# A change to a kernel

A Trainium2 kernel in raw Bass. Each change is traced through the code before it is run; then its result is given, and at the end why.

## The inputs

From the reference program:

~~~python
D_MODEL = 1024
BATCH = 1
SEQ = 512
DEPTH = 2
CHUNK = 64
Q_BLOCK = 128
N_MIXERS = 2
SB_HEADS = 16
SB_HEAD_DIM = D_MODEL // SB_HEADS
DIFF_HEADS = 8
DIFF_HEAD_DIM = D_MODEL // (2 * DIFF_HEADS)
DIFF_V_DIM = 2 * DIFF_HEAD_DIM
ROPE_THETA = 500000.0
ROT_DIM = DIFF_HEAD_DIM // 4
D_FF = -(-8 * D_MODEL // (3 * 256)) * 256
EPS = 1e-6
NEG_INF = -1e30
N_SB = (DEPTH + 1) // 2
N_DIFF = DEPTH // 2
DEPTH_2 = 1
NORM_EPS = 1e-6
POOL_WINDOWS = (2, 4, 8, 16)
POOL_GROUPS = 4
POOL_WIDTH = D_MODEL // 2
POOL_GROUP_DIM = POOL_WIDTH // POOL_GROUPS
ATTN_HEADS = 8
ATTN_HEAD_DIM = 64
ATTN_WIDTH = ATTN_HEADS * ATTN_HEAD_DIM
SSD_HEAD_DIM = 64
SSD_WIDTH = D_MODEL
SSD_HEADS = SSD_WIDTH // SSD_HEAD_DIM
SSD_GROUPS = 2
SSD_STATE = 128
SSD_CONV = 4
SSD_CHUNK = 128
SSD_CONV_CH = SSD_WIDTH + 2 * SSD_GROUPS * SSD_STATE
N_BRANCH = 3
FFN_DIM = 2816
FFN_CONV = 3
IN_TOTAL = sum(IN_SPLITS)
_drawn_inputs = setup_inputs
def setup_inputs(seed=0):
    out = dict(first_inputs(seed))
    for name, value in second_inputs(seed + 1).items():
        if name != "x":
            out[name + "_2"] = value
    return out
def setup_inputs(seed=0):
    import zlib
    import numpy as np
    out = dict(_drawn_inputs(seed))
    spreads = {}
    factors = {'q_norm': 4.804,
     'k_norm': 4.826,
     'lambda_k1': 175.104,
     'lambda_q2': 6.997,
     'lambda_k2': 8.0,
     'sub_norm': 4.884,
     'norm_mix_2': 4.574,
     'ssd_conv_b_2': 6.147,
     'ssd_norm_2': 23.5,
     'norm_ffn_2': 6.045,
     'ffn_conv_b_2': 6.19,
     'norm_final_2': 25.535,
     'lambda_q1': 64.0,
     'ssd_d_2': 64.0,
     'pool_scale_2': 2.715}
    for name, (base, spread) in spreads.items():
        noise = np.random.default_rng([zlib.crc32(name.encode()), seed]).standard_normal(out[name].shape)
        drawn = base * np.exp(spread * noise) if base else spread * noise
        out[name] = jnp.asarray(drawn.astype(out[name].dtype))
    for name, factor in factors.items():
        out[name] = (out[name] * factor).astype(out[name].dtype)
    return out
~~~

## The kernel

This version passes the check below. Parts that the changes do not touch are left out, as marked.

~~~python
import numpy as np
import concourse.bass as bass
from concourse import mybir
from contextlib import ExitStack
P = 128
SEQ = 512
DM = 1024
KT = DM // P
DFF = 2816
FT = DFF // P
NB = SEQ // P
HIDE = -float(2 ** 100)
# ... lines 13 to 17 left out
CREDIT = 2
TABLES = ["ident", "ones", "ones64"]
EXACT = ["neg_from", "neg_before", "keep_ssd", "pick"]
MASKS = ["ident", "hide_sb", "hide_diff", "hide_causal"]
# ... lines 22 to 25 left out
T_SIGN = T_HALF_PI + 1
T_EXACT = T_SIGN + 1
# ... lines 28 to 62 left out
R_ANORM, R_FNORM, R_MNORM, R_FNORM2, R_FINAL = 0, 16, 32, 40, 48
R_PSCALE, R_SCW, R_SCB, R_SNORM = 56, 60, 108, 120
R_FCW, R_FCB, R_QN, R_KN, R_SUB = 128, 260, 304, 305, 306
R_ALL = 307
class At:
    def __init__(self, first, reg=None, step=0):
        self.first, self.reg, self.step = first, reg, step
    def __add__(self, k):
        return At(self.first + k, self.reg, self.step)
    def of(self, times, plus=0):
        k = times * self.first + plus
        return k if self.reg is None else self.reg * (times * self.step) + k
    @property
    def slot(self):
        return self.first % 2
    def half(self):
        return At(self.first // 2, self.reg, self.step // 2)
    def ds(self, size=1):
        return bass.ds(self.of(size), size)
    def ds_from(self, first):
        return bass.ds(self.of(1, first), 1)
    def scale(self, m):
        return At(self.first * m, self.reg, self.step * m)
class Steps:
    def __init__(self, eng, sem, start):
        self.eng, self.sem, self.start, self.n = eng, sem, start, 0
# ... lines 89 to 103 left out
def three_blocks(nc, tables, x, positions, attn_norm, w_in, w_out, q_norm, k_norm, lambda_q1, lambda_k1,
# ... lines 105 to 116 left out
    R_INIT, R_WO, R_DN = 0, [8, 24, 40], [16, 32, 48]
    G_AFTER_WO, G_AFTER_DN = [R_FNORM, R_FNORM + 8, R_FNORM2], [R_ANORM + 8, R_MNORM, R_FINAL]
    ctx = ExitStack()
    with ctx:
        def sem(name):
            return ctx.enter_context(nc.semaphore(name))
# ... lines 123 to 127 left out
        xT = fixed("xT", [P, KT, SEQ])
        h_hi_at = top[0]
        h_hi = fixed("h_hi", [P, KT, SEQ], f32r)
        h_lo = fixed("h_lo", [P, KT, SEQ], f32r)
# ... lines 132 to 134 left out
        tab = fixed("tab", [P, T_EXACT])
        exact = fixed("exact", [P, len(EXACT) * P], f32r)
        masks = fixed("masks", [P, len(MASKS) * P], bf16)
        vec = fixed("vec", [P, R_ALL + 1])
        rsB = fixed("rsB", [P, SEQ])
        sq = fixed("sq", [P, SEQ])
        sq_sum = fixed("sq_sum", [P, SEQ])
# ... lines 142 to 148 left out
        def place(at):
            at = [arena0 + at]
            def new(name, shape, dt=f32):
                t = nc.alloc_sbuf_tensor_at(name, shape, dt, offset=at[0])
                at[0] += 4 * int(np.prod(shape[1:])) + 31 & ~31
                assert at[0] <= nc.sbuf_usable_end, (name, at[0], nc.sbuf_usable_end)
                return t
            return new
        new = place(0)
        x_tok = new("x_tok", [P, NB, DM])
# ... lines 159 to 165 stand in the diff
        qb = [new(f"qb{s}", [P, SEQ]) for s in range(2)]
        kb = [new(f"kb{s}", [P, SEQ]) for s in range(2)]
        vf = new("vf", [P, SEQ])
# ... lines 169 to 172 left out
        soft_t = new("soft_t", [P, 2, sum(SPAN)])
        soft = new("soft", [P, 2, sum(SPAN)])
        soft_hi = new("soft_hi", [P, 2, sum(SPAN)], f32r)
        soft_lo = new("soft_lo", [P, 2, sum(SPAN)], f32r)
        wgt = new("wgt", [P, 2, sum(SPAN)])
        new = place(mix0)
# ... lines 179 to 187 left out
        new = place(0)
# ... lines 189 to 191 left out
        new = place(48 * 1024)
        y_raw = new("y_raw", [P, KT, SEQ])
        new = place(64 * 1024)
        pad = [new(f"pad{s}", [P, 16 + SEQ]) for s in range(3)]
        pdev, pout = new("pdev", [P, SEQ]), new("pout", [P, SEQ])
        new = place(64 * 1024)
# ... lines 198 to 203 left out
        new = place(32 * 1024)
        fprobT = new("fprobT", [P, 2, NB, SEQ])
        new = place(64 * 1024)
# ... lines 207 to 217 left out
        new = place(32 * 1024)
# ... lines 219 to 222 left out
        new = place(91 * 1024)
        fd_z, fd_l = new("fd_z", [48, SEQ]), new("fd_l", [48, SEQ])
        fd_0, fd_c = new("fd_0", [48, SEQ]), new("fd_c", [48, SEQ])
        new = place(103 * 1024)
        grs = [new(f"grs{g}", [P, SEQ]) for g in range(2)]
        new = place(107 * 1024)
        c_fox, c_ssd = new("c_fox", [P, SEQ], f32r), new("c_ssd", [P, SEQ], f32r)
        new = place(109 * 1024)
        w7_hi = [new(f"w7_hi{f}", [P, P], f32r) for f in range(2)]
        w7_lo = [new(f"w7_lo{f}", [P, P], f32r) for f in range(2)]
        new = place(111 * 1024)
        dtT = new("dtT", [P, 2, NB, 16])
        cT = new("cT", [P, NB, 16])
        new = place(64 * 1024)
# ... lines 237 to 239 left out
        new = place(107 * 1024)
        g_sig.append(new("g_sig1", [P, SEQ]))
        m_sum = new("m_sum", [P, SEQ])
        new = place(88 * 1024)
        out_tok = new("out_tok", [P, NB, DM])
        new = place(105 * 1024)
        rs_tok = new("rs_tok", [P, NB])
        new = place(96 * 1024)
        cpad = [new(f"cpad{s}", [P, 2 + SEQ]) for s in range(2)]
        cout = [new(f"cout{s}", [P, SEQ]) for s in range(2)]
        new = place(0)
# ... lines 251 to 257 left out
        S2 = [ctx.enter_context(nc.psum_tensor(f"S{s}", [P, 2, SEQ], f32)) for s in range(2)]
        S = [S2[s // 2][:, s % 2, :] for s in range(4)]
        ob = ctx.enter_context(nc.psum_tensor("ob", [P, SEQ], f32))
        misc = ctx.enter_context(nc.psum_tensor("misc", [P, SEQ], f32))
        second_half = (ob, lin[(V_DN[2] + KT - 2) % 2], lin[(V_DN[2] + KT - 1) % 2], misc)
        def table(name):
            n = TABLES.index(name)
            return tab[:, n * P:(n + 1) * P]
        def table_r(name):
            n = EXACT.index(name)
            return exact[:, n * P:(n + 1) * P]
# ... lines 269 to 278 stand in the diff
        lin_done = sem("lin_done")
        evac = sem("evac")
# ... lines 281 to 287 stand in the diff
        stored = sem("stored")
        sp_turn = sem("sp_turn")
        sb_z, sb_soft_t, sb_soft, sb_exp_in = sem("sb_z"), sem("sb_soft_t"), sem("sb_soft"), sem("sb_exp_in")
# ... lines 291 to 308 left out
        exact_done = sem("exact_done")
# ... lines 310 to 318 left out
        def _(sp):
            N_SETUP = [0]
            def setup(dst, src, to=setup_in):
                sp.dma_start(dst, src).then_inc(to, 16)
                N_SETUP[0] += 1
            def load(u, w, col, kt0=0, kts=KT):
                sp.wait_ge(lo_ready, u.of(1, 1))
                if kts == 4:
# ... lines 327 to 337 stand in the diff
                             (R_FINAL, 8, norm_final_2.rearrange("(k p) -> k p", p=P)),
                             (R_PSCALE, 4, pool_scale_2.rearrange("l (k p) -> (l k) p", p=P)),
                             (R_SCW, 48, ssd_conv_w_2[0].rearrange("j (k p) -> (j k) p", p=P)),
                             (R_SCB, 12, ssd_conv_b_2.rearrange("l (k p) -> (l k) p", p=P)),
                             (R_SNORM, 8, ssd_norm_2.rearrange("l (k p) -> (l k) p", p=P))):
                setup(rows[0][r0:r0 + n, :], v, rows_in)
            fcw = ffn_conv_w_2[0].rearrange("j (k p) -> (j k) p", p=P)
            setup(rows[1][:, :], fcw[0:P, :], rows_in)
            setup(rows[2][0:4, :], fcw[P:P + 4, :], rows_in)
            setup(rows[2][4:48, :], ffn_conv_b_2.rearrange("l (k p) -> (l k) p", p=P), rows_in)
            for half in range(2):
# ... lines 349 to 360 stand in the diff
            setup(cols[32:48, C_A:C_A + 1], ssd_a_log_2[0].rearrange("(h o) -> h o", o=1))
            setup(skip[:, :], ssd_d_2[0].partition_broadcast(P))
            assert N_SETUP[0] == ROWS_IN + SETUPS
            def qkv(layer, pairs, w, u0, cols):
                def one(n, last=None, loaded=0):
                    for j, c in enumerate(cols[loaded:], loaded):
                        load(n.scale(3) + (u0 + j), w, n.of(P, c))
# ... lines 368 to 370 left out
                by_two(sp, pairs, one, 0 if u0 else 2)
# ... lines 372 to 391 left out
            if until == 3:
# ... lines 393 to 396 left out
                sp.wait_ge(lo_ready, u.of(1, 1))
                for c, x0, n, s_in in ((0, X_F, 8, fd_in), (32, X_DT, 16, raw_in[u.slot])):
                    sp.dma_start(raw[u.slot][:, :, c:c + n], kview(w2)[:, :, x0:x0 + n]).then_inc(s_in, 16)
# ... lines 400 to 413 left out
                for b in range(NB):
                    sp.wait_ge(fin_first, b + 1)
                    sp.wait_ge(fin_second, b + 1)
                    sp.dma_start(out[0, P * b:P * b + P, :], out_tok[:, b, :]).then_inc(stored, 16)
                sp.wait_ge(stored, 64)
                return
            sp.wait_ge(resid, 3 * (R_DN[until - 1] + 8))
            sp.dma_start(out.rearrange("o (k p) t -> p (o k) t", p=P), xT[:, :, :]).then_inc(stored, 16)
            sp.wait_ge(stored, 16)
        @block.scalar
        def _(act):
            act.sem_inc(sq_ready, CREDIT)
            act.sem_inc(sb_w, CREDIT)
            act.sem_inc(df_ors, CREDIT)
            def hi(u):
                act.wait_ge(raw_in[u.slot], u.half().of(16, 16))
                act.wait_ge(lin_done, u.of(1, 1))
                act.activation(w_hi[u.slot][:, :, :], raw[u.slot][:, :, :], ACT.Copy).then_inc(hi_ready, 1)
            def squares(v, r):
                act.wait_ge(evac, v.of(1, 1 + CREDIT))
                act.wait_ge(sq_sums, r.of(1, 2))
                act.activation(sq[:, :], xt[r.slot][:, :], ACT.Square).then_inc(sq_ready, 1)
            def token_scale(n, u=None):
                if u is not None:
                    hi(At(u + 1))
                if n:
                    act.wait_ge(ss_done, n)
                act.activation(rsB[:, :], misc[:, :], ACT.Ln, scale=1.0 / DM, bias=eps_col).then_inc(rs_ready, 1)
                act.wait_ge(rs_ready, 2 * n + 1)
                act.activation(rsB[:, :], rsB[:, :], ACT.Exp, scale=-0.5).then_inc(rs_ready, 1)
            def rotary_and_exps():
# ... lines 445 to 452 left out
                act.activation(lam_sum[:, :], lam_sum[:, :], ACT.Exp).then_inc(prep_act, 1)
                act.activation(cols[32:48, C_A:C_A + 1], cols[32:48, C_A:C_A + 1], ACT.Exp).then_inc(prep_act, 1)
            def stick_breaking(u0):
                def soften(n, g):
# ... lines 457 to 461 left out
                    act.activation(soft_j, soft_j, ACT.Exp, scale=-1.0).then_inc(sb_soft_t, 1)
                    act.wait_ge(sb_soft_t, t.of(3, 2))
                    act.activation(soft_j, soft_j, ACT.Ln, bias=1.0).then_inc(sb_soft_t, 1)
                def weights(n, g):
                    t, j = n.scale(4) + g, NB - 1 - g
                    act.wait_ge(sb_exp_in, t.of(1, 1))
                    act.activation(wgt[:, :, OFF[j]:OFF[j] + SPAN[j]], S2[g % 2][:, :, 0:SPAN[j]], ACT.Exp).then_inc(sb_w, 1)
# ... lines 469 to 493 left out
            def differential(u0, v0):
                def exps(n, i):
                    N = P * (i + 1)
                    act.wait_ge(df_max, n.of(12, 3 * i + 3))
                    for m in range(2):
                        act.activation(prob[i % 2][m][:, 0:N], S[2 * (i % 2) + m][:, 0:N], ACT.Exp,
                                       bias=dmax[:, i % 2, m:m + 1], scale=q_inv[n.slot][:, i, m:m + 1], accum_out=dsum[:, i % 2, m:m + 1]).then_inc(df_p, 1)
# ... lines 501 to 608 left out
            def decays():
                act.wait_ge(fd_step, FD_SUMS)
                for c in range(NB):
                    act.activation(fd_l[32:48, P * c:P * c + P], fd_c[32:48, P * c:P * c + P], ACT.Exp, scale=-1.0,
                                   bias=fd_c[32:48, P * c + P - 1:P * c + P]).then_inc(fd_dec, 1)
            def forgetting():
                def exps(n, i):
                    N, t = P * (i + 1), 4 * n + i
                    act.wait_ge(fx_max, 2 * t + 2)
                    for a in range(2):
                        act.activation(fprob[i % 2][:, a, 0:N], S2[i % 2][:, a, 0:N], ACT.Exp, bias=fmax[:, i, a:a + 1],
                                       accum_out=fsum[:, i, a:a + 1]).then_inc(fx_p, 1)
                def keep(n, i):
# ... lines 622 to 625 left out
                    act.activation(fprobT[:, :, 0:i + 1, P * i:P * i + P],
                                   S2[i % 2][:, :, 0:P * (i + 1)].rearrange("p a (j c) -> p a j c", c=P),
                                   ACT.Copy).then_inc(fx_copied, 1)
# ... lines 629 to 657 left out
            def ssd():
# ... lines 659 to 661 left out
                def silu_z(n):
                    act.wait_ge(evac, V_SSD + 2 * n + 2 + CREDIT)
                    act.activation(zs[n % 2][:, :], z_raw[:, :], ACT.Silu).then_inc(sd_z, 1)
                def group_log(g):
                    act.wait_ge(sd_gs, 4 * g + 4)
                    act.activation(grs[g][:, :], S[3][:, :], ACT.Ln, scale=1.0 / 512, bias=eps_col).then_inc(sd_grs, 1)
                def group_root(g):
                    act.wait_ge(sd_grs, 2 * g + 1)
                    act.activation(grs[g][:, :], grs[g][:, :], ACT.Exp, scale=-0.5).then_inc(sd_grs, 1)
# ... lines 671 to 674 left out
                for n in range(KT):
                    hi(At(U_SSD + 2 * n + 3))
                    for a in range(2):
                        act.wait_ge(sd_dec, 2 * n + a + 1)
                        act.activation(E[a][:, :], S[a][:, :], ACT.Exp).then_inc(sd_E, 1)
                    for a in range(2):
                        for c in range(NB):
                            k = slice(P * c, P * c + P)
                            act.activation(L[a][:, k], S[a][:, k], ACT.Relu, scale=-1.0,
                                           bias=cT[:, c, 2 * n + a:2 * n + a + 1]).then_inc(sd_gap, 1)
                        act.wait_ge(sd_gap, NB * (2 * n + a + 1))
                        act.activation(L[a][:, :], L[a][:, :], ACT.Exp, scale=-1.0).then_inc(sd_L, 1)
# ... lines 687 to 693 left out
                    else:
                        act.wait_ge(evac, V_MRG + 1 + CREDIT)
# ... lines 696 to 699 left out
                    act.activation(y_sq[:, :], y_raw[:, n, :], ACT.Square).then_inc(sd_sq, 1)
# ... lines 701 to 704 left out
            def merge():
                def one(f, last, first=False):
                    for b in range(3):
# ... lines 708 to 712 left out
                        act.wait_ge(evac, f.of(6, V_MRG + 2 * b + 1 + CREDIT))
                        act.activation(g_sig[b % 2][:, :], g_raw[b % 2][:, :], ACT.Sigmoid).then_inc(mg_sig, 1)
                        if first and b == 1:
                            for n in range(4, KT):
                                act.wait_ge(sd_post, POST_SCALED[n])
                                act.activation(ys_hi[:, n, :], y_raw[:, n, :], ACT.Copy).then_inc(sd_hi, 1)
# ... lines 719 to 721 left out
            def conv_swiglu(u0):
# ... lines 723 to 725 left out
                    hi(f.scale(2) + (u0 + 2))
                    act.wait_ge(cv_step, f.of(6, FFCV + 3))
                    act.activation(gate_s[:, :], cout[0][:, :], ACT.Silu).then_inc(ff_silu, 1)
# ... lines 729 to 750 stand in the diff
                else:
                    differential(U_QKV[l], V_QKV[l])
                residual_begun(U_WO[l], V_WO[l], R_WO[l])
                token_scale(2 * l + 1, U_FF[l])
# ... lines 755 to 758 left out
                token_scale(2 * l + 2, None if end else (U_QKV[1], U_POOL)[l])
            if until == 3:
# ... lines 761 to 775 left out
                act.activation(rs_tok[:, :], misc[:, 0:16 * NB:16], ACT.Ln, scale=1.0 / DM, bias=eps_col).then_inc(rs_ready, 1)
                act.wait_ge(rs_ready, 13)
                act.activation(rs_tok[:, :], rs_tok[:, :], ACT.Exp, scale=-0.5).then_inc(rs_ready, 1)
                act.wait_ge(rs_ready, 14)
                for b in range(NB):
                    act.wait_ge(fin_tr, b + 1)
                    act.activation(out_tok[:, b, 0:SEQ], S[b][:, :], ACT.Copy, scale=rs_tok[:, b:b + 1]).then_inc(fin_first, 1)
        @block.vector
        def _(dve):
            dve.sem_inc(evac, CREDIT)
            dve.sem_inc(lo_ready, CREDIT)
# ... lines 787 to 793 left out
            def split(u):
                dve.wait_ge(hi_ready, u.of(1, 1))
                dve.tensor_tensor(w_lo[u.slot][:, :, :], raw[u.slot][:, :, :], w_hi[u.slot][:, :, :].bitcast(f32),
                                  ALU.subtract).then_inc(lo_ready, 1)
# ... lines 798 to 801 left out
            def residual_tile(v, u, f, r, gain, last):
                dve.wait_ge(sq_ready, r.of(1, 1))
# ... lines 804 to 806 left out
            def residual_sum(acc, f, r):
                dve.tensor_tensor(xt[r.slot][:, :], acc[:, :], xT[:, f.ds(), :], ALU.add).then_inc(evac, 1)
            def residual_rest(v, f, r, gain, last):
# ... lines 810 to 818 left out
                if not last:
                    dve.wait_ge(sq_ready, r.of(1, 1 + CREDIT))
                    dve.wait_ge(sq_sums, r.of(1, 2))
                    dve.tensor_tensor(sq_sum[:, :], sq_sum[:, :], sq[:, :], ALU.add).then_inc(sq_sums, 1)
            def residual(v0, u0, r0, gain, per=1):
                if r0 > KT:
                    dve.wait_ge(ss_done, r0 // KT - 1)
                dve.memset(sq_sum[:, :], 0.0).then_inc(sq_sums, 1)
# ... lines 827 to 837 left out
            def residual_begun(l, gain):
# ... lines 839 to 841 left out
                dve.memset(sq_sum[:, :], 0.0).then_inc(sq_sums, 1)
                def take(f):
# ... lines 844 to 847 left out
                    dve.tensor_tensor(xT[:, f, :], out_bank(l, f)[:, :], xT[:, f, :], ALU.add).then_inc(evac, 1)
                def rest(f):
# ... lines 850 to 852 left out
                    dve.tensor_scalar(h_hi[:, f, :], xT[:, f, :], g, None, ALU.mult).then_inc(resid, 2)
                    dve.wait_ge(resid, 3 * r + 2)
                    dve.scalar_tensor_tensor(h_lo[:, f, :], xT[:, f, :], g, h_hi[:, f, :].bitcast(f32), ALU.mult,
                                             ALU.subtract).then_inc(resid, 1)
                    if f < KT - 1:
                        dve.wait_ge(sq_ready, r + 1 + CREDIT)
                        dve.wait_ge(sq_sums, r + 2)
                        dve.tensor_tensor(sq_sum[:, :], sq_sum[:, :], sq[:, :], ALU.add).then_inc(sq_sums, 1)
# ... lines 861 to 877 left out
            def stick_breaking(u0, v0):
                def qkv_tile(n, j):
                    v = n.scale(3) + (v0 + j)
                    leave(v, n.scale(3) + (u0 + j))
                    dst = (qb[n.slot], kb[n.slot], vf)[j]
                    dve.scalar_tensor_tensor(dst[:, :], lin[v.slot][:, :], 0.125 if j == 0 else 1.0, rsB[:, :],
                                             ALU.mult, ALU.mult).then_inc(evac, 1)
# ... lines 885 to 909 left out
                def pair(n, last):
# ... lines 911 to 919 left out
                    if not last:
                        qkv_tile(n + 1, 0)
                        split(u + 2)
                        qkv_tile(n + 1, 1)
                    softplus(n, 3)
                    split(u + 3)
                    if not last:
                        softplus(n + 1, 0)
                        qkv_tile(n + 1, 2)
                    output(n)
                    if not last:
                        values(n + 1)
                split(At(u0))
                split(At(u0 + 1))
# ... lines 934 to 943 stand in the diff
                split(At(u0 + 3))
                finish_preparing()
                by_two(dve, KT, pair)
            def differential(u0, v0):
                def maxima(n, i):
                    s = Steps(dve, df_max, n.scale(12) + 3 * i)
                    dve.wait_ge(df_z, n.of(4, i + 1))
                    for m in range(2):
                        s.did(dve.tensor_reduce(dmax[:, i % 2, m:m + 1], S[2 * (i % 2) + m][:, 0:P * (i + 1)], AX.X, ALU.max))
# ... lines 953 to 969 left out
                def qkv_tile(n, j):
                    v = n.scale(3) + (v0 + j)
                    leave(v, n.scale(3) + (u0 + j))
                    dst = (q_raw[0], q_raw[1], vf)[j]
                    dve.tensor_tensor(dst[:, :], lin[v.slot][:, :], rsB[:, :], ALU.mult).then_inc(evac, 1)
# ... lines 975 to 1048 left out
            def swiglu(layer, u0, v0):
                def one(f, last):
# ... lines 1051 to 1053 left out
                    dve.tensor_tensor(gate[:, :], lin[v.slot][:, :], rsB[:, :], ALU.mult).then_inc(evac, 1)
# ... lines 1055 to 1314 left out
            def merge():
                def begin():
# ... lines 1317 to 1331 left out
                    def gate_of(b):
                        v = v0 + 2 * b
                        leave(v, u0 + 2 * b)
                        dve.tensor_tensor(g_raw[b % 2][:, :], lin[v.slot][:, :], rsB[:, :], ALU.mult).then_inc(evac, 1)
# ... lines 1336 to 1363 left out
                def one(f, last):
                    s = Steps(dve, mg_step, f.scale(4) + 1)
                    v0, u0 = f.scale(6) + V_MRG, f.scale(6) + U_MRG
                    for b in range(3):
                        v = v0 + 2 * b
                        leave(v, u0 + 2 * b)
                        dve.tensor_tensor(g_raw[b % 2][:, :], lin[v.slot][:, :], rsB[:, :], ALU.mult).then_inc(evac, 1)
# ... lines 1371 to 1388 left out
            def conv_swiglu(u0, v0):
# ... lines 1390 to 1392 left out
                def one(f, last):
                    for j in range(2):
# ... lines 1395 to 1397 left out
                        dve.tensor_tensor(cpad[j][:, 2:], lin[v.slot][:, :], rsB[:, :], ALU.mult).then_inc(evac, 1)
# ... lines 1399 to 1414 left out
            def last_residual():
                dve.wait_ge(ss_done, R_DN[2] // KT - 1)
                dve.memset(sq_sum[:, :], 0.0).then_inc(sq_sums, 1)
                for f in range(KT):
# ... lines 1419 to 1422 left out
                    dve.wait_ge(sq_ready, r.of(1, 1))
                    leave(v, u)
                    dve.tensor_tensor(xt[r.slot][:, :], lin[v.slot][:, :], xT[:, f, :], ALU.add).then_inc(evac, 1)
# ... lines 1426 to 1428 left out
                    if f < KT - 1:
                        dve.wait_ge(sq_ready, r.of(1, 1 + CREDIT))
                        dve.wait_ge(sq_sums, r.of(1, 2))
                        dve.tensor_tensor(sq_sum[:, :], sq_sum[:, :], sq[:, :], ALU.add).then_inc(sq_sums, 1)
                        split(u + 2)
            def final():
                dve.wait_ge(rs_ready, 14)
                for b in range(NB):
                    dve.wait_ge(fin_tr, NB + b + 1)
                    dve.tensor_scalar(out_tok[:, b, SEQ:DM], second_half[b][:, :], rs_tok[:, b:b + 1], None, ALU.mult)\
                       .then_inc(fin_second, 1)
            prep_steps = Steps(dve, prep, At(0))
# ... lines 1441 to 1448 stand in the diff
                s.settle()
                s.did(dve.tensor_scalar(whole[:, :], turn[:, :], float(1 / (2 * np.pi)), ROUND, ALU.mult, ALU.add))
                s.settle()
                s.did(dve.tensor_scalar(whole[:, :], whole[:, :], ROUND, None, ALU.subtract))
# ... lines 1453 to 1457 left out
                assert s.n == PREP_TURN
                pairs_ = lam_in[:, :, :].rearrange("p (m t) d -> p m t d", t=2)
                s.did(dve.tensor_tensor(lam_prod[:, :, :], pairs_[:, :, 0, :], pairs_[:, :, 1, :], ALU.mult))
# ... lines 1461 to 1466 stand in the diff
                for c, r0, k in ((C_QG, R_QN, 0.125), (C_KG, R_KN, 1.0), (C_SUB, R_SUB, 1.0 - LAM_INIT)):
                    s.did(dve.tensor_scalar(cols[:, c:c + 1], vec[:, r0:r0 + 1], k, None, ALU.mult))
                for a in range(2):
# ... lines 1470 to 1474 left out
                s.did(dve.tensor_scalar(cols[:, C_QS:C_KS + 1], cols[:, C_QS:C_KS + 1], tab[:, T_SIGN:T_SIGN + 1], None, ALU.mult))
                dve.wait_ge(prep_act, 5)
                s.did(dve.tensor_scalar(cols[32:48, C_A:C_A + 1], cols[32:48, C_A:C_A + 1], -1.0, None, ALU.mult))
                dve.wait_ge(prep_act, 4)
                s.did(dve.tensor_tensor(cols[:, C_NLAM:C_NLAM + 1], lam_sum[:, 1:2], lam_sum[:, 0:1], ALU.subtract))
# ... lines 1480 to 1501 stand in the diff
                (stick_breaking, differential)[l](U_QKV[l], V_QKV[l])
                residual_begun(l, G_AFTER_WO[l])
                dve.wait_ge(rs_ready, 4 * l + 4)
                swiglu(l, U_FF[l], V_FF[l])
                residual(V_DN[l], U_DN[l] + 2, R_DN[l], G_AFTER_DN[l], 3)
            if until == 3:
                dve.wait_ge(rs_ready, 10)
# ... lines 1509 to 1515 left out
                dve.wait_ge(rs_ready, 12)
# ... lines 1517 to 1520 left out
        def _(pe):
            pe.sem_inc(lin_done, CREDIT)
            pe.sem_inc(df_pv, 1)
            def product(u, v, hi, lo, k0=0, kts=KT, first=True, last=True, parts=(0, 1, 2), ks=None, late=None, free=None):
                acc, wh, wl = lin[v.slot][:, :], w_hi[u.slot], w_lo[u.slot]
                ks = range(kts) if ks is None else ks
                for part in parts:
                    if part == 0:
                        pe.wait_ge(hi_ready, u.of(1, 1))
                        if first:
                            pe.wait_ge(evac, v.of(1, 1) if free is None else free)
                    if part == 2:
                        pe.wait_ge(lo_ready, u.of(1, 1 + CREDIT))
                    for k in ks:
                        if late and part < 2 and k == kts - 1:
                            pe.wait_ge(late[0], late[1 + part])
                        ins = pe.matmul(acc, (wh, wh, wl)[part][:, k, :], (hi, lo, hi)[part][:, k0 + k, :],
                                        start=first and part == 0 and k == 0, stop=last and part == 2 and k == kts - 1)
                if 2 in parts and ks[-1] == kts - 1:
                    ins.then_inc(lin_done, 1)
            def sum_squares(r0):
                pe.wait_ge(sq_sums, r0 + KT + 1)
                pe.matmul(misc[:, :], table("ones"), sq_sum[:, :], start=True, stop=False)
                pe.wait_ge(sq_ready, r0 + KT + CREDIT)
                pe.matmul(misc[:, :], table("ones"), sq[:, :], start=False, stop=True).then_inc(ss_done, 1)
            def begin_out(l, f, parts, rows=range(KT - 1)):
                u, acc = At(U_WO[l] + f), out_bank(l, f)
                wh, wl = w_hi[u.slot], w_lo[u.slot]
                for part in parts:
# ... lines 1550 to 1553 left out
                    if part == 2:
                        pe.wait_ge(lo_ready, u.of(1, 1 + CREDIT))
# ... lines 1556 to 1560 left out
            def end_out(l, late):
                k = KT - 1
                sem_o, o_hi_there, o_lo_there = late
# ... lines 1564 to 1583 left out
            def stick_breaking(u0, v0, late):
                def scores(n, g):
                    j = NB - 1 - g
                    pe.wait_ge(evac, n.of(3, v0 + 2 + CREDIT))
# ... lines 1588 to 1610 left out
                def weigh(n, g):
# ... lines 1612 to 1615 left out
                    pe.wait_ge(sb_w, (n.scale(4) + g).of(1, 1 + CREDIT))
# ... lines 1617 to 1622 left out
                def turn_values(n):
                    pe.wait_ge(evac, n.of(3, v0 + 3 + CREDIT))
# ... lines 1625 to 1628 left out
                def linear(n, j, parts=(0, 1, 2), late=None):
                    product(n.scale(3) + (u0 + j), n.scale(3) + (v0 + j), h_hi, h_lo, parts=parts, late=late)
                def pair(n, last):
# ... lines 1632 to 1658 left out
                    weigh(n, 3)
                    if last:
                        begin_out(0, 3, (0,))
# ... lines 1662 to 1681 stand in the diff
                linear(At(0), 2, (1, 2))
                scores(At(0), 1)
                turn_values(At(0))
                pe.wait_ge(vec_ready, 2)
                by_two(pe, KT, pair)
            def differential(u0, v0, late):
                def scores(n, i):
# ... lines 1689 to 1691 left out
                    for m in range(2):
                        rows_, dst = slice(64 * m, 64 * m + 64), S[2 * (i % 2) + m]
# ... lines 1694 to 1707 left out
                def qk_sum(n, j, ahead=True):
# ... lines 1709 to 1711 left out
                    if j == 0:
                        pe.matmul(ob[:, :], table("ones64"), q_sq[:, :], start=True, stop=True).then_inc(df_sum, 1)
# ... lines 1714 to 1731 left out
                def out_sum(n):
                    pe.wait_ge(df_osq, n.of(1, 1))
                    pe.wait_ge(df_p, n.of(8, 8))
                    pe.matmul(S[2][:, :], table("ones"), o_sq[:, :], start=True, stop=True).then_inc(df_osum, 1)
                def linear(n, j, parts=(0, 1, 2), late=None):
                    product(n.scale(3) + (u0 + j), n.scale(3) + (v0 + j), h_hi, h_lo, parts=parts, late=late)
# ... lines 1738 to 1827 left out
            def forgetting(last_mix):
                def linear(n, j, parts=(0, 1, 2)):
                    product(At(U_FOX + 3 * n + j), At(V_FOX + 3 * n + j), h_hi, h_lo, parts=parts)
# ... lines 1831 to 1922 left out
            def group_sum(n):
# ... lines 1924 to 1926 left out
                pe.matmul(S[3][:, :], table("ones"), y_sq[:, :], start=n % 4 == 0, stop=n % 4 == 3).then_inc(sd_gs, 1)
            def ssd():
# ... lines 1929 to 1935 left out
                for n in range(KT):
                    g = n // 4
                    for a in range(2):
                        r, e = slice(64 * a, 64 * a + 64), 2 * n + a
                        pick = table_r("pick")[r, e:e + 1]
                        pe.matmul(S[a][:, :], pick.to_broadcast([64, P]), c_ssd[r, :], start=True, stop=True).then_inc(sd_dec, 1)
# ... lines 1942 to 1989 left out
            def final():
# ... lines 1991 to 1996 left out
                for b in range(NB):
                    turn(b, 0, S[b])
                pe.wait_ge(sq_sums, R_DN[2] + KT + 1)
                pe.wait_ge(sq_ready, R_DN[2] + KT + CREDIT)
                for b in range(NB):
                    for part, first in ((sq_sum, True), (sq, False)):
                        ins = pe.matmul(misc[:, 16 * b:16 * b + 16], part[:, P * b:P * b + P], table("ones")[:, 0:16], start=first,
                                        stop=not first)
                ins.then_inc(ss_done, 1)
                pe.wait_ge(fin_step, KT)
                for b in range(NB):
# ... lines 2008 to 2028 stand in the diff
                for n, m in enumerate((P, P, 51)):
                    pe.transpose(ob[:, n * P:n * P + m], rows[n][0:m, :], table("ident")[0:m, 0:m]).then_inc(vec_tr, 1)
            def h_late(r_end):
                return resid, 3 * r_end - 1, 3 * r_end
            ff_parts = [(0, 8), (8, 8), (16, 6)]
            for l in range(min(until, 2)):
                r = R_DN[l - 1] if l else R_INIT
                if l:
                    pe.wait_ge(resid, 3 * (r + 7))
# ... lines 2038 to 2040 left out
                pe.wait_ge(resid, 3 * (R_WO[l] + 7))
# ... lines 2042 to 2047 left out
            if until == 3:
                pe.wait_ge(resid, 3 * (R_DN[1] + 7))
# ... lines 2050 to 2056 left out
                product(At(U_WO[2]), At(V_WO[2]), m_hi, m_lo, ks=range(KT - 1))
                residual(U_WO[2], V_WO[2], m_hi, m_lo, [(0, KT)], (mg_step, m - 1, m), KT - 1)
                pe.wait_ge(resid, 3 * (R_WO[2] + 7))
                swiglu(U_FF[2], V_FF[2], R_WO[2], h_late(R_WO[2] + 8))
                g = 3 * FT * 3
                pe.wait_ge(ff_step, g - 3)
# ... lines 2063 to 2068 stand in the diff
POST_HI, POST_ALL = 15, 20
FFCV = 4 * 12
PREP_TURN, PREP_LAM = 8, 10
_INS = ["x", "positions", "attn_norm", "w_in", "w_out", "q_norm", "k_norm", "lambda_q1", "lambda_k1", "lambda_q2",
# ... lines 2073 to 2076 left out
def kernel(**inputs):
# ... lines 2078 to 2089 left out
    tables = nc.dram_tensor("in_tables_dram", t.shape, _mybir.dt.from_np(t.dtype), kind="ExternalInput").ap()
    out = nc.dram_tensor("out_0_dram", (1, SEQ, DM), _mybir.dt.float32, kind="ExternalOutput").ap()
    three_blocks(nc, tables, out=out, **args)
    r = _run(nc, [arrays], core_ids=[0])
    return r.results[0]["out_0_dram"]
~~~

## The check

Each version is built for the chip and then run in the instruction-level simulator with its race detector on. The run must end, and the outputs must be finite and agree with the reference within bounds. A version can fail by a data race, a semaphore race, a deadlock, NaN or inf, wrong values, a read of memory that it has not written, or a refusal by the build. The simulator fills memory that was never written with NaN and refuses most reads of bytes that still belong to an earlier tile.

## Change 1, to the kernel above

~~~diff
--- before.py
+++ after.py
@@ -159,7 +159,10 @@
         rows = [new(f"rows{n}", [P, P]) for n in range(3)]
         pos_i, turn, whole = new("pos_i", [P, SEQ], i32), new("turn", [P, SEQ]), new("whole", [P, SEQ])
         exact_in = new("exact_in", [P, (len(EXACT) + len(MASKS)) * P])
+        x_ss, x_rs_tok = new("x_ss", [P, NB]), new("x_rs_tok", [P, NB])
         lam_in, lam_prod, lam_sum = new("lam_in", [P, 4, 64]), new("lam_prod", [P, 2, 64]), new("lam_sum", [P, 2])
+        new = place(100 * 1024)
+        x_squared = new("x_squared", [P, DM])
         new = place(0)
         o_hi = new("o_hi", [P, KT, SEQ], f32r)
         o_lo = new("o_lo", [P, KT, SEQ], f32r)
@@ -269,10 +272,10 @@
         def mask(name):
             n = MASKS.index(name)
             return masks[:, n * P:(n + 1) * P]
-        tab_in, rows_in = sem("tab_in"), sem("rows_in")
+        ident_in, tab_in, rows_in = sem("ident_in"), sem("tab_in"), sem("rows_in")
         x_in = [sem(f"x_in{c}") for c in range(4)]
         setup_in = sem("setup_in")
-        x_kept = sem("x_kept")
+        x_kept, x_kept_act = sem("x_kept"), sem("x_kept_act")
         x_hi = sem("x_hi")
         raw_in = [sem("raw_in0"), sem("raw_in1")]
         hi_ready, lo_ready = sem("hi_ready"), sem("lo_ready")
@@ -281,7 +284,7 @@
         vec_tr, vec_ready = sem("vec_tr"), sem("vec_ready")
         x_tr = sem("x_tr")
         sq_ready, sq_sums = sem("sq_ready"), sem("sq_sums")
-        x_sq = sem("x_sq")
+        x_rs, x_spread = sem("x_rs"), sem("x_spread")
         ss_done = sem("ss_done")
         rs_ready = sem("rs_ready")
         resid = sem("resid")
@@ -327,11 +330,15 @@
                     sp.sem_inc(sp_turn, 1)
                 sp.dma_start(raw[u.slot][:, 0:kts, :], kview(w)[:, kt0:kt0 + kts, bass.ds(col, P)])\
                   .then_inc(raw_in[u.slot], 16)
-            sp.dma_start(tab[:, :], tables[:, 0:T_EXACT]).then_inc(tab_in, 16)
-            sp.dma_start(rows[0][R_ANORM:R_ANORM + 16, :], attn_norm.rearrange("l (k p) -> (l k) p", p=P)).then_inc(tab_in, 16)
             for c, x_c in enumerate(x_in):
                 k = slice(2 * P * c, 2 * P * c + 2 * P)
                 sp.dma_start(x_tok[:, :, k], x[0].rearrange("(b p) d -> p b d", p=P)[:, :, k]).then_inc(x_c, 16)
+            load(At(0), w_in[0], 0)
+            load(At(1), w_in[0], DM)
+            setup(pos_i[:, :], positions[0, :].partition_broadcast(P))
+            setup(exact_in[:, :], tables[:, T_EXACT:])
+            for n, v in enumerate((lambda_q1, lambda_k1, lambda_q2, lambda_k2)):
+                setup(lam_in[:, n, :], v[0, :].partition_broadcast(P))
             for r0, n, v in ((R_FNORM, 16, ffn_norm.rearrange("l (k p) -> (l k) p", p=P)),
                              (R_MNORM, 8, norm_mix_2.rearrange("l (k p) -> (l k) p", p=P)),
                              (R_FNORM2, 8, norm_ffn_2.rearrange("l (k p) -> (l k) p", p=P)),
@@ -349,12 +356,6 @@
                 setup(rows[2][48:49, 64 * half:64 * half + 64], q_norm, rows_in)
                 setup(rows[2][49:50, 64 * half:64 * half + 64], k_norm, rows_in)
             setup(rows[2][50:51, :], sub_norm, rows_in)
-            load(At(0), w_in[0], 0)
-            load(At(1), w_in[0], DM)
-            setup(exact_in[:, :], tables[:, T_EXACT:])
-            setup(pos_i[:, :], positions[0, :].partition_broadcast(P))
-            for n, v in enumerate((lambda_q1, lambda_k1, lambda_q2, lambda_k2)):
-                setup(lam_in[:, n, :], v[0, :].partition_broadcast(P))
             setup(pmix[:, :, :], pool_mix_2[0].rearrange("g c d -> c g d"))
             setup(cols[0:8, C_FDB:C_FDB + 1], f_bias_2[0].rearrange("(h o) -> h o", o=1))
             setup(cols[32:48, C_FDB:C_FDB + 1], ssd_dt_bias_2[0].rearrange("(h o) -> h o", o=1))
@@ -729,22 +730,29 @@
                 one(At(0), False, True)
                 one(At(1), False)
                 by_two(act, FT, one, 2)
+            act.dma_start(tab[:, 0:P], tables[:, 0:P]).then_inc(ident_in, 16)
+            act.dma_start(rows[0][R_ANORM:R_ANORM + 16, :], attn_norm.rearrange("l (k p) -> (l k) p", p=P)).then_inc(ident_in, 16)
+            act.dma_start(tab[:, P:], tables[:, P:T_EXACT]).then_inc(tab_in, 16)
             act.preload_act_table_set("natural_log_exp_and_others")
-            act.wait_ge(tab_in, 32)
             eps_col = tab[:, T_EPS:T_EPS + 1]
+            act.wait_ge(vec_ready, 1)
             for f in range(KT):
-                act.wait_ge(x_kept, f + 1)
-                if f >= 2:
-                    act.wait_ge(x_sq, f - 1)
-                act.activation((sq, sq_sum)[f % 2][:, :], xT[:, f, :], ACT.Square).then_inc(sq_ready, 1)
-                if f == 0:
-                    act.wait_ge(vec_ready, 1)
-                act.activation(h_hi[:, f, :], xT[:, f, :], ACT.Copy, scale=vec[:, R_ANORM + f:R_ANORM + f + 1]).then_inc(x_hi, 1)
-                if f == 3:
+                act.wait_ge(x_tr, f + 1)
+                act.activation(h_hi[:, f, :], S[f % 4][:, :], ACT.Copy, scale=vec[:, R_ANORM + f:R_ANORM + f + 1]).then_inc(x_hi, 1)
+                if f in X_ACT:
+                    act.activation(xT[:, f, :], S[f % 4][:, :], ACT.Copy).then_inc(x_kept_act, 1)
+                if f == 5:
                     hi(At(0))
             hi(At(1))
-            act.wait_ge(x_sq, KT)
-            token_scale(0)
+            for b in range(NB):
+                act.activation(x_squared[:, :], x_tok[:, b, :], ACT.Square, accum_out=x_ss[:, b:b + 1]).then_inc(sq_ready, 2)
+                act.wait_ge(sq_ready, CREDIT + 2 * b + 2)
+            act.wait_ge(tab_in, 16)
+            act.activation(x_rs_tok[:, :], x_ss[:, :], ACT.Ln, scale=1.0 / DM, bias=eps_col).then_inc(x_rs, 1)
+            act.wait_ge(x_rs, 1)
+            act.activation(x_rs_tok[:, :], x_rs_tok[:, :], ACT.Exp, scale=-0.5).then_inc(x_rs, 1)
+            act.wait_ge(x_spread, 1)
+            act.activation(rsB[:, :], misc[:, :], ACT.Copy).then_inc(rs_ready, 2)
             for l in range(min(until, 2)):
                 if l == 0:
                     stick_breaking(U_QKV[l])
@@ -934,10 +942,11 @@
                 prepare()
                 dve.wait_ge(rs_ready, 2)
                 qkv_tile(At(0), 0)
+                prepare_masks()
+                qkv_tile(At(0), 1)
                 split(At(u0 + 2))
                 dve.wait_ge(vec_tr, 4)
                 dve.tensor_copy(vec[:, 16:R_ALL], ob[:, 16:R_ALL]).then_inc(vec_ready, 1)
-                qkv_tile(At(0), 1)
                 softplus(At(0), 0)
                 qkv_tile(At(0), 2)
                 values(At(0))
@@ -1441,8 +1450,6 @@
             def prepare():
                 s = prep_steps
                 dve.wait_ge(setup_in, 16 * SETUPS)
-                dve.tensor_copy(masks[:, :], exact_in[:, len(EXACT) * P:]).then_inc(exact_done, 1)
-                dve.tensor_copy(exact[:, :], exact_in[:, 0:len(EXACT) * P]).then_inc(exact_done, 1)
                 s.did(dve.tensor_copy(turn[:, :], pos_i[:, :]))
                 s.settle()
                 s.did(dve.tensor_scalar(turn[:, :], turn[:, :], tab[:, T_FREQ:T_FREQ + 1], None, ALU.mult))
@@ -1461,6 +1468,9 @@
                 s.settle()
                 s.did(dve.tensor_reduce(lam_sum[:, :], lam_prod[:, :, :], AX.X, ALU.add))
                 assert s.n == PREP_LAM
+            def prepare_masks():
+                dve.tensor_copy(masks[:, :], exact_in[:, len(EXACT) * P:]).then_inc(exact_done, 1)
+                dve.tensor_copy(exact[:, :], exact_in[:, 0:len(EXACT) * P]).then_inc(exact_done, 1)
             def finish_preparing():
                 dve.wait_ge(vec_ready, 2)
                 s = prep_steps
@@ -1480,22 +1490,16 @@
                 s.settle()
                 s.did(dve.tensor_scalar(cols[:, C_NLAM:C_NLAM + 1], cols[:, C_NLAM:C_NLAM + 1], LAM_INIT, None, ALU.subtract))
                 s.settle()
-            def h_lo_tile(f):
-                if f == 0:
-                    dve.wait_ge(vec_ready, 1)
-                dve.wait_ge(x_hi, f + 1)
-                dve.wait_ge(x_kept, f + 1)
-                dve.scalar_tensor_tensor(h_lo[:, f, :], xT[:, f, :], vec[:, R_ANORM + f:R_ANORM + f + 1],
-                                         h_hi[:, f, :].bitcast(f32), ALU.mult, ALU.subtract).then_inc(resid, 3)
+            dve.wait_ge(vec_tr, 1)
+            dve.tensor_copy(vec[:, 0:16], ob[:, 0:16]).then_inc(vec_ready, 1)
+            dve.wait_ge(vec_ready, 1)
             for f in range(KT):
                 dve.wait_ge(x_tr, f + 1)
-                dve.tensor_copy(xT[:, f, :], S[f % 4][:, :]).then_inc(x_kept, 1)
-                if f == 0:
-                    dve.wait_ge(vec_tr, 1)
-                    dve.tensor_copy(vec[:, 0:16], ob[:, 0:16]).then_inc(vec_ready, 1)
-                else:
-                    h_lo_tile(f - 1)
-            h_lo_tile(KT - 1)
+                if f not in X_ACT:
+                    dve.tensor_copy(xT[:, f, :], S[f % 4][:, :]).then_inc(x_kept, 1)
+                dve.wait_ge(x_hi, f + 1)
+                dve.scalar_tensor_tensor(h_lo[:, f, :], S[f % 4][:, :], vec[:, R_ANORM + f:R_ANORM + f + 1],
+                                         h_hi[:, f, :].bitcast(f32), ALU.mult, ALU.subtract).then_inc(resid, 3)
             for l in range(min(until, 2)):
                 if l:
                     dve.wait_ge(rs_ready, 4 * l + 2)
@@ -1662,20 +1666,28 @@
                     if not last:
                         scores(n + 1, 1)
                         turn_values(n + 1)
-                def first_rows(ks):
-                    for k in ks:
-                        pe.wait_ge(x_hi, k + 1)
-                        product(At(u0), At(v0), h_hi, h_lo, parts=(0,), ks=[k])
-                first_rows(range(KT - 2))
-                x_squares(KT - 2)
-                first_rows([KT - 2])
-                x_squares(KT - 1)
-                first_rows([KT - 1])
-                pe.wait_ge(resid, 3 * (R_INIT + 7))
-                linear(At(0), 0, (1, 2), late=late)
+                def first_row(k):
+                    pe.wait_ge(x_hi, k + 1)
+                    product(At(u0), At(v0), h_hi, h_lo, parts=(0,), ks=[k])
+                def first_row_lo(k):
+                    pe.wait_ge(resid, 3 * (R_INIT + k + 1))
+                    product(At(u0), At(v0), h_hi, h_lo, parts=(1,), ks=[k])
+                for k in range(KT):
+                    first_row(k)
+                pe.wait_ge(x_kept_act, len(X_ACT))
+                for k in range(KT - 1):
+                    first_row_lo(k)
                 linear(At(0), 1, (0,))
+                first_row_lo(KT - 1)
+                linear(At(0), 0, (2,))
+                linear(At(0), 1, (1,))
+                pe.wait_ge(x_rs, 2)
+                for b in range(NB):
+                    ins = pe.matmul(misc[:, P * b:P * b + P], x_rs_tok[:, b:b + 1].to_broadcast([P, P]), table("ident"), start=True,
+                                    stop=True)
+                ins.then_inc(x_spread, 1)
                 turn_vectors()
-                linear(At(0), 1, (1, 2))
+                linear(At(0), 1, (2,))
                 linear(At(0), 2, (0,))
                 pe.wait_ge(exact_done, 2)
                 scores(At(0), 0)
@@ -2008,21 +2020,19 @@
                     if b == 3:
                         pe.wait_ge(rs_ready, 13)
                     turn(b, 1, second_half[b])
-            def x_squares(f):
-                pe.wait_ge(sq_ready, f + 1 + CREDIT)
-                pe.matmul(misc[:, :], table("ones"), (sq, sq_sum)[f % 2][:, :], start=f == 0, stop=f == KT - 1).then_inc(x_sq, 1)
-            pe.wait_ge(tab_in, 32)
+            pe.wait_ge(ident_in, 32)
             pe.transpose(ob[:, 0:16], rows[0][0:16, :], table("ident")[0:16, 0:16]).then_inc(vec_tr, 1)
             for f in range(KT):
                 if f % 2 == 0:
                     pe.wait_ge(x_in[f // 2], 16)
                 if f >= 4:
-                    pe.wait_ge(x_kept, f - 3)
+                    pe.wait_ge(resid, 3 * (R_INIT + f - 3))
+                    pe.wait_ge(x_kept, f - 3 - sum(k < f - 3 for k in X_ACT))
+                    if f - 4 in X_ACT:
+                        pe.wait_ge(x_kept_act, X_ACT.index(f - 4) + 1)
                 for b in range(NB):
                     ins = pe.transpose(S[f % 4][:, b * P:(b + 1) * P], x_tok[:, b, f * P:(f + 1) * P], table("ident"))
                 ins.then_inc(x_tr, 1)
-                if f > 1:
-                    x_squares(f - 2)
             def turn_vectors():
                 pe.wait_ge(rows_in, 16 * ROWS_IN)
                 pe.wait_ge(vec_ready, 1)
@@ -2063,6 +2073,7 @@
                 residual(U_DN[2], V_DN[2], gu_hi, gu_lo, ff_parts, (ff_step, g - 1, g))
                 final()
 ROWS_IN, SETUPS = 16, 11
+X_ACT = (1, 3, 5)
 FD_FOX, FD_SUMS, FD_ALL = 11, 17, 22
 SB_SOFT = (0, 3, 7, 11, 15)
 POST_SCALED = {4: 9, 5: 10, 6: 11, 7: 12}
~~~

### Trace

1. The hunks in order.
   - Arena: `x_ss`, `x_rs_tok` are added before `lam_in`, and `x_squared` sits at 100 KiB.
   - Semaphores: `ident_in`, `x_kept_act`, `x_rs`, `x_spread` are new. `x_sq` is gone.
   - SP: the `tab` and `R_ANORM` loads leave. The weight loads, `pos_i`, `exact_in` and the lambdas move forward.
   - Act: it issues three DMAs (`ident_in` twice, `tab_in` once). `h_hi` now comes from `S[f % 4]`, xT for f = 1, 3, 5 is copied on act, and the norm is computed by token.
   - DVE order: `prepare_masks()` moves after `qkv_tile(At(0), 0)`, and the mask copies leave `prepare`.
   - DVE start: the vec copy comes first, and `h_lo` reads `S[f % 4]`.
   - PE: the first product is reordered and `x_rs_tok` is spread into `misc`. The transposes wait on `ident_in`, `resid`, `x_kept`, `x_kept_act`.
   - `X_ACT = (1, 3, 5)`.

2. Setup counts. `setup_in` still receives the same set: `exact_in`, `pos_i` and four lambdas among 11. Only their order changed, and the waiter wants all `16 * SETUPS`. `rows_in` keeps 16. `load(At(0))` waits `lo_ready >= 1`, met by the DVE credit of 2. These counts hold.

3. `sq_ready`. The old total was 2 + 8 = 10. Now it is 2 + 4 * 2 = 10, with act waiting 4, 6, 8, 10 after each block. `rs_ready` received 1 + 1 and now receives 2 at once, so later waits for 4 and more still count from 2. `resid` still gets 3 per tile, 24 in all. The totals agree.

4. Does the spread matmul give the right values? `lhsT` is `x_rs_tok[:, b]` broadcast to [128, 128] and rhs is the identity, so out[m, n] = sum over k of rs[k] * I[k, n] = rs[n]. Columns 128b to 128b+127 receive the token scales of block b on every partition. PE waits `x_rs >= 2`, which act raises after Ln and Exp. Act then waits `x_spread` before reading `misc`. The four starts in one bank clear bits only, nothing accumulates, and the values are sound.

5. Reuse of the S banks. PE at f = 4 waits `resid >= 3`, `x_kept >= 1` and has `0 in X_ACT` false. At f = 5 it waits `resid >= 6`, `x_kept >= 1` (2 minus one), `x_kept_act >= 1`. At f = 7, k < 4 holds for 1 and 3, so `x_kept >= 2` and `x_kept_act >= 2`. `h_lo` waited on `x_hi`, so `resid` also covers act's `h_hi` read. Overwriting is closed. PE waits `x_kept_act >= 3` before going on to scores.

6. Deadlock? Act for f waits `x_tr >= f+1`, and DVE waits `x_tr` and then `x_hi`. Act's `hi(At(0))` after f = 5 needs `raw_in0`, issued by SP early. `vec_ready >= 1` comes from DVE after `vec_tr`, which PE raises after `ident_in >= 32`. PE waits `exact_done >= 2` after the spread; DVE raises it in `prepare_masks`, after `rs_ready >= 2` and `qkv_tile(At(0), 0)`, whose product PE has finished in `linear(At(0), 0, (2,))`. The second tile, `linear(At(0), 1, (2,))`, precedes scores and needs `split` of unit 1, done before `prepare`. No cycle is seen.

7. Two engines reading one bank. After `x_tr >= 1`, act runs `act.activation(h_hi[:, 0, :], S[0][:, :], ...)`. DVE, after the same `x_tr >= 1`, runs `dve.tensor_copy(xT[:, 0, :], S[0][:, :])`. Is there an edge between them? DVE waits `x_hi` only after its copy, and act waits only `vec_ready >= 1`, raised before the DVE loop. None exists. For f = 1, act copies `S[1]` to xT after raising `x_hi`, while DVE may read `S[1]` for `h_lo` as soon as `x_hi >= 2`. The last trip, f = 7, repeats the f = 0 pattern on `S[3]`. The Trainium skill's PSUM page says that ScalarE and VectorE reads of one bank and quadrant at the same time raise `PSUM_COLLISION`, reads against reads included. The old code had only DVE read S here, with act reading xT. This is a real conflict by that page.

8. Who orders readers of `tab` beyond the identity? Formerly PE waited `tab_in >= 32` before raising `vec_tr`, and DVE waited `vec_tr`, so every DVE read of `tab` followed both loads. Now `tab[:, P:]` is a separate DMA on `tab_in`, and PE waits only `ident_in >= 32`. The only printed wait on `tab_in` is act's `act.wait_ge(tab_in, 16)`, after the squares.
   - DVE reaches `prepare()` after `split(At(u0))` and `split(At(u0 + 1))`, which need `hi_ready` up to 2. Act raises that in `hi(At(1))`, before its `tab_in` wait.
   - `prepare` waits `setup_in >= 176`, made of SP loads. It then multiplies `turn` by `tab[:, T_FREQ:T_FREQ + 1]`.
   - `rs_ready >= 2`, which would carry `tab_in`, is waited only after `prepare()`.
   - The definition of `T_FREQ` is left out, but the first P columns are filled by the identity, so the frequency column lies in the second DMA.

9. Can another edge close step 8? `vec_tr >= 1` carries `ident_in` only, and `x_tr` carries `x_in`. Issue of the `tab[:, P:]` DMA precedes act's work, but the Trainium skill's DMA page says that only the full completion semaphore shows landing. So the DMA write of the frequency column and the DVE read of it are ordered by nothing printed. In time the data has probably landed, so the symptom is a reported race rather than NaN. PE's use of `table("ones")` comes later than edges carrying `rs_ready`.

10. New buffers. `x_squared` is written by act four times and has no reader. Those of its later neighbours in the arena that DVE writes are reached after `rs_ready >= 2`; those that act writes come behind act's own `sq_ready` waits. `x_ss` gets four separate columns, with waits between. The exact offsets of the neighbours are partly left out. `x_tok` is still read by act's squares, finished before `x_rs`, ahead of later writers of that area that follow `rs_ready`. Nothing more arises.

11. Forecast. The missing order between the `tab_in` DMA and the DVE read of `T_FREQ` holds on every schedule. Separately, act and DVE may read the same S bank together from the very first tile. Both are of one kind: accesses that nothing orders, a bank conflict among them. Counts, values and progress look sound, so the race detector should be what stops this version.

Verdict before the run: it fails with a data race (chance of passing: 6 in 100).

### Result

The version failed with a data race.

~~~text
PsumBankConflict: PSUM bank conflict (core 0): Activation READ(S0) and the earlier DVE READ(S0) both use PSUM bank 2, partitions 0-31, and nothing orders them: the earlier instruction is DVE instruction #2 and engine Activation is only synchronized with DVE instructions through #1.
Prior Instruction I-2945 : DVE TensorCopy wait:S[x_tr]>=1 out=[dt.float32@xT_49_set:[[4096, 128], [1, 512]]] in=[dt.float32@S0_set:[[1024, 128], [1, 512]]]  update:S[x_kept]++1
Current Instruction I-1047 : ACT Activation wait:S[x_tr]>=1 out=[dt.float32r@h_hi_50_set:[[4096, 128], [1, 512]]] in=[dt.float32@S0_set:[[1024, 128], [1, 512]], 0, dt.float32@vec_61_set:[[308, 128], [1, 1]], 0] func=ActivationFunctionType.Copy  update:S[x_hi]++1
~~~

## Trying a fix

Step 7 found it: DVE #2, the `x_kept` copy, and Activation's `h_hi` read share `S0`, bank 2, after only `x_tr`. DVE must wait `x_hi` before copying, and `x_kept_act` before `h_lo` on `X_ACT` tiles. Step 8's `T_FREQ` race needs DVE to wait `tab_in`.

~~~diff
--- before.py
+++ after.py
@@ -1450,4 +1450,5 @@
             def prepare():
                 s = prep_steps
+                dve.wait_ge(tab_in, 16)
                 dve.wait_ge(setup_in, 16 * SETUPS)
                 s.did(dve.tensor_copy(turn[:, :], pos_i[:, :]))
@@ -1496,7 +1497,9 @@
             for f in range(KT):
                 dve.wait_ge(x_tr, f + 1)
-                if f not in X_ACT:
+                dve.wait_ge(x_hi, f + 1)
+                if f in X_ACT:
+                    dve.wait_ge(x_kept_act, X_ACT.index(f) + 1)
+                else:
                     dve.tensor_copy(xT[:, f, :], S[f % 4][:, :]).then_inc(x_kept, 1)
-                dve.wait_ge(x_hi, f + 1)
                 dve.scalar_tensor_tensor(h_lo[:, f, :], S[f % 4][:, :], vec[:, R_ANORM + f:R_ANORM + f + 1],
                                          h_hi[:, f, :].bitcast(f32), ALU.mult, ALU.subtract).then_inc(resid, 3)
~~~

On every tile act's reads of the S bank now end before DVE's begin, and PE's wait on `resid` carries both before the bank is rewritten. The new waits need only earlier act work and an unconditional DMA, so no cycle forms; no count changes. The remaining risk is `x_squared` at 100 KiB, whose neighbours in left-out lines could still clash. That weighs moderately, so a pass is more likely than not. Chance of passing: 77 in 100.

The patched version passed the check.

The pass confirms that the patched order of the S reads holds in the simulator; nothing was run on a chip. The patch cures the conflict and gives up the overlap of act's and DVE's reads of one S tile, while the change's other parts stay. The `tab_in` wait rests on the left-out value of `T_FREQ`, and no run tested it alone. The `x_hi` wait is not the only order that serves for the reported pair: act could instead wait for DVE's `x_kept` copy before its `h_hi` read, which no run tried.

## Why change 1 failed

The rule is on the PSUM page of the Trainium skill: two engines may not use one bank and partition quadrant unordered, even when both only read. Before the change only DVE read `S[f % 4]`; act read `xT` after `x_kept`.

A run on a chip could go wrong if the reads overlap: the page reports error 1004 and mostly wrong data for colliding readers.

The trace in hindsight. The forecast was right, and step 7 decided it.

Step 11 puts the `tab_in` gap beside the bank conflict; the run stopped at the conflict. The gap of steps 8 and 9 therefore never showed by itself, and the patched version closes it with `dve.wait_ge(tab_in, 16)` in `prepare()`. Step 8 rests on the left-out definition of `T_FREQ`, and step 10 on arena offsets that are partly left out.

The later pass supports the counts of steps 2 and 3, whose lines the patched version keeps, and agrees with the progress argued in step 6.

To carry over. When a change lets a second engine read or write a PSUM bank, check that completion waits order every pair of accesses by the two engines that share the bank and a partition quadrant, reads against reads included, because a shared wait on the producer orders neither engine against the other.
